# A change to a kernel

A Trainium2 kernel in Tile. Each change is traced through the code before it is run; then its result is given, and at the end why.

## The inputs

From the reference program:

~~~python
D_MODEL = 1024
BATCH = 1
SEQ = 512
DEPTH = 1
SSM_WIDTH = D_MODEL
SSM_GROUP = 16
SSM_GROUPS = SSM_WIDTH // SSM_GROUP
SSM_STATE = 64
SSM_CHUNK = 128
DT_MIN = 1e-3
DT_MAX = 1e-1
HEAD_DIM = 64
HEADS_PER_GROUP = D_MODEL // 128
DILATED_GROUPS = ((128, 1), (512, 4), (2048, 16))
N_DIL = len(DILATED_GROUPS)
ATTN_WIDTH = HEADS_PER_GROUP * HEAD_DIM
QKV_WIDTH = N_DIL * ATTN_WIDTH
ROPE_DIM = HEAD_DIM // 4
ROPE_THETA = 500000.0
Q_BLOCK = 128
NEG_INF = -1e30
EPS = 1e-6
SPLITS = (SSM_WIDTH, SSM_WIDTH, QKV_WIDTH, QKV_WIDTH, QKV_WIDTH, ATTN_WIDTH, D_MODEL, D_MODEL)
IN_WIDTH = sum(SPLITS)
kernel_name = "hybrid_s5_dilated_attn_gated_block"
~~~

The reference program's inputs, by name, type and shape:

~~~text
x: float32 [1, 512, 1024]
positions: int32 [1, 512]
norm_w: float32 [1, 1024]
w_in: float32 [1, 1024, 9216]
lam_re: float32 [1, 64, 64]
lam_im: float32 [1, 64, 64]
log_dt: float32 [1, 64]
b_re: float32 [1, 64, 64, 16]
b_im: float32 [1, 64, 64, 16]
c_re: float32 [1, 64, 16, 64]
c_im: float32 [1, 64, 16, 64]
d_skip: float32 [1, 1024]
w_glu: float32 [1, 1024, 1024]
q_norm_w: float32 [1, 3, 64]
k_norm_w: float32 [1, 3, 64]
w_ssm_out: float32 [1, 1024, 1024]
w_attn_out: float32 [1, 512, 1024]
w_o: float32 [1, 1024, 1024]
~~~

## The kernel

This version passes the check below. Parts that the changes do not touch are left out, as marked.

~~~python
import math
from contextlib import ExitStack
import numpy as np
import concourse.bass as bass
import concourse.tile as tile
from concourse import mybir
from concourse.masks import make_identity
from concourse._compat import with_exitstack
F32 = mybir.dt.float32
F32R = mybir.dt.float32r
I32 = mybir.dt.int32
AF = mybir.ActivationFunctionType
ALU = mybir.AluOpType
AX = mybir.AxisListType
PSUM = bass.MemoryType.PSUM
DRAM = bass.MemoryType.DRAM
P = 128
D = 1024
S = 512
KT = D // P
NB = S // P
G = 64
N = 64
Q = 16
T = 8
C = S // T
NJ = 8
NI = C // NJ
HD = 64
NP = 4
NG = 3
U0, ZS0, Q0, K0, V0, ZA0, RS0, RA0 = 0, 1024, 2048, 3584, 5120, 6656, 7168, 8192
EPS = 1e-6
BIG = 1e30
MAGIC = 12582912.0
# ... lines 36 to 38 left out
GELU_C = 0.7978845608028654
# ... lines 40 to 43 left out
PI_LO = float(np.nextafter(np.float32(math.pi), np.float32(0)))
INV_FREQ = [float(np.float32(np.float64(500000.0) ** np.float64(np.float32(-2.0 * i / 16.0)))) for i in range(8)]
@with_exitstack
def tile_hybrid_block(ctx: ExitStack, tc: tile.TileContext, x, positions, norm_w, w_in, lam_re, lam_im,
# ... lines 48 to 52 left out
    class Traced:
        def __init__(self, eng):
            self.eng = eng
            self.last = None
        def __getattr__(self, name):
            f = getattr(self.eng, name)
            if not callable(f):
                return f
            def call(*a, **k):
                r = f(*a, **k)
                if in_order[0] and name != "dma_start":
                    if self.last is not None:
                        tc.add_manual_dep(r.ins, self.last.ins.name, NOSYNC, reason="in order")
                    self.last = r
                return r
            return call
    NOSYNC = mybir.DependencyInfo(mybir.DependencyClass.NoSync, mybir.DependencyReason.DATA)
    act, dve = Traced(nc.scalar), Traced(nc.vector)
    last = [None]
    class pe:
        @staticmethod
        def matmul(*a, **k):
            last[0] = nc.tensor.matmul(*a, **k)
        @staticmethod
        def transpose(*a, **k):
            last[0] = nc.tensor.transpose(*a, **k)
    def queued():
        return tc.issue_after(last[0].ins)
    dbg = dbg or {}
    cst = ctx.enter_context(tc.tile_pool(name="cst", bufs=1))
    wp = ctx.enter_context(tc.tile_pool(name="wp", bufs=3))
    big = ctx.enter_context(tc.tile_pool(name="big", bufs=1))
    tmp = ctx.enter_context(tc.tile_pool(name="tmp", bufs=6))
    sml = ctx.enter_context(tc.tile_pool(name="sml", bufs=2))
    dram = ctx.enter_context(tc.tile_pool(name="dram", bufs=1, space=DRAM))
    ps_first = ExitStack()
    ps_p = ps_first.enter_context(tc.tile_pool(name="ps_p", bufs=3, space=PSUM))
    ps_g = ps_first.enter_context(tc.tile_pool(name="ps_g", bufs=5, space=PSUM))
    scr_t = big.tile([P, 4096], F32, name="scr", tag="s4")
    scr_o = [0]
    def scr(shape, dtype=F32):
        n = int(np.prod(shape[1:]))
        o = scr_o[0]
        scr_o[0] += n
        assert scr_o[0] <= 4096
        v = scr_t[0:shape[0], o:o + n]
        if len(shape) == 3:
            v = v.rearrange("p (a b) -> p a b", b=shape[2])
        elif len(shape) == 4:
            v = v.rearrange("p (a b c) -> p a b c", b=shape[2], c=shape[3])
        return v if dtype == F32 else v.bitcast(dtype)
    def bank(name):
        return ps_g.tile([P, 512], F32, name=name, tag="g")
    def t2k(name, dtype=F32):
        return tmp.tile([P, 512], dtype, name=name, tag="t2k")
    def split(hi, lo, src, scale=1.0, lo_eng=None):
        e = lo_eng or dve
        act.activation(hi, src, AF.Copy, scale=scale)
        if scale == 1.0:
            e.tensor_tensor(lo, src, hi.bitcast(F32), op=ALU.subtract)
        else:
            e.scalar_tensor_tensor(lo, src, scale, hi.bitcast(F32), op0=ALU.mult, op1=ALU.subtract)
    def rsqrt(y, v, shape, ta, tb, iters=3):
        dve.tensor_scalar(ta.bitcast(I32), v.bitcast(I32), 1, None, op0=ALU.logical_shift_right)
        dve.tensor_scalar(y.bitcast(I32), ta.bitcast(I32), -1.0, float(0x5F3759DF), op0=ALU.mult, op1=ALU.add)
        for _ in range(iters):
            dve.tensor_tensor(ta, y, y, op=ALU.mult)
            dve.scalar_tensor_tensor(tb, ta, -0.5, v, op0=ALU.mult, op1=ALU.mult)
            dve.scalar_tensor_tensor(y, tb, 1.5, y, op0=ALU.add, op1=ALU.mult)
    def mm3(o, lh, ll, rh, rl, first, last):
        pe.matmul(o, lh, rh, start=first, stop=False, skip_group_check=True)
        pe.matmul(o, lh, rl, start=False, stop=False, skip_group_check=True)
        pe.matmul(o, ll, rh, start=False, stop=last, skip_group_check=True)
# ... lines 126 to 128 left out
    def section(w, k0, k1, *cols):
        return [w[0][k0 * P:k1 * P, c:c + n] for c, n in cols]
    def cm_spec(w, c0, kts=KT):
        return (section(w, 0, kts, (c0, P)), kts, P)
    def tok_spec(w, *cols):
        return [(section(w, 4 * h, 4 * h + 4, *cols), 4, 256) for h in range(2)]
    def wide_spec(w, *cols):
        return [(section(w, 2 * h, 2 * h + 2, *cols), 2, 512) for h in range(4)]
# ... lines 137 to 140 left out
    for kind, c in order:
        if kind == "v":
            plan += tok_spec(w_in, (V0 + 512, P), (V0 + 1024, P))
        else:
            plan.append(cm_spec(w_in, {"za": ZA0, "zs": ZS0, "rs": RS0, "ra": RA0, "v0": V0}[kind] + c * P))
    for c in range(KT):
        plan.append(cm_spec(w_glu, c * P))
    for c in range(KT):
        plan.append(cm_spec(w_ssm_out, c * P))
    def head(base, g, hp):
        return (base + g * 512 + hp * P, P)
    for hp in range(NP):
        plan += wide_spec(w_in, head(Q0, 0, hp), head(K0, 0, hp), head(Q0, 1, hp), head(K0, 1, hp))
        if hp == 0:
            plan += tok_spec(w_in, head(Q0, 2, hp), head(K0, 2, hp))
            plan.append(cm_spec(w_in, RA0 + n_ra * P))
        else:
            plan += wide_spec(w_in, head(Q0, 2, hp), head(K0, 2, hp), head(V0, 1, hp), head(V0, 2, hp))
            plan.append(cm_spec(w_in, V0 + hp * P))
    for c in range(n_ra + 1, KT):
        plan.append(cm_spec(w_in, RA0 + c * P))
# ... lines 162 to 166 left out
    def prefetch(n):
        while len(loaded) < min(n, len(plan)):
            loaded.append(load_w(*plan[len(loaded)]))
    def get_w():
        i = taken[0]
        taken[0] += 1
        prefetch(i + 1 + look)
        return loaded[i]
    def load_w(srcs, kts, cols):
        if len(loaded) < len(early):
            raw = early[len(loaded)]
        else:
            raw = wp.tile([P, kts, cols], F32, name="w_raw", tag="w_raw", bufs=2)
            w = cols // len(srcs)
            for i, s in enumerate(srcs):
                sp.dma_start(raw[:, :, i * w:(i + 1) * w], s.rearrange("(k p) c -> p k c", p=P))
        hi = wp.tile([P, kts, cols], F32R, name="w_hi", tag="w_hi")
        lo = wp.tile([P, kts, cols], F32R, name="w_lo", tag="w_lo")
        split(hi, lo, raw, lo_eng=lo_w[0])
        return hi, lo
    def cm_unit(rh, rl, kts=KT):
        hi, lo = get_w()
        ps = ps_p.tile([P, 512], F32, name="pj", tag="pj")
        for k in range(kts):
            mm3(ps, hi[:, k], lo[:, k], rh[:, k], rl[:, k], k == 0, k == kts - 1)
        return ps
    ident = cst.tile([P, P], F32, name="ident")
    make_identity(nc, ident)
    nw8 = big.tile([KT, P], F32, name="nw8", tag="s7a")
    act.dma_start(nw8, norm_w[0].rearrange("(k p) -> k p", p=P))
    nwc = cst.tile([P, KT], F32, name="nwc")
    nps = bank("nps")
    pe.transpose(nps[:, 0:KT], nw8, ident[:KT, :KT])
    dve.tensor_copy(nwc, nps[:, 0:KT])
# ... lines 201 to 206 left out
    x_all = big.tile([P, NB, D], F32, name="x_all", tag="s3")
    x_t = [x_all[:, r] for r in range(NB)]
    xv = x[0].rearrange("(i r) d -> r i d", r=NB)
    early_t = big.tile([P, 4, KT, P], F32, name="w_early", tag="s2")
    early = [early_t[:, i] for i in range(4)]
    H = G // 2
    dd = big.tile([P, 4096], F32, name="dd", tag="s1")
    D1 = dd[:, 0:1024].rearrange("p (a g q) -> p a g q", a=2, g=H)
    BB = dd[:, 2560:4096].rearrange("p (a g q) -> p a g q", a=3, g=H)
# ... lines 216 to 220 left out
    for o, i in moves:
        if prev is None:
            prev = sp.dma_start(o, i)
        else:
            with tc.issue_after(prev.ins):
                n = sp.dma_start(o, i)
            prev = n
    hT_hi = cst.tile([P, KT, S], F32R, name="hT_hi")
    hT_lo = cst.tile([P, KT, S], F32R, name="hT_lo")
# ... lines 230 to 234 left out
    junk = big.tile([P, 2, D], F32, name="junk", tag="s6b")
    def sum_sq(r):
        if r % 2 == 0:
            act.activation(junk[:, 0], x_t[r], AF.Square, accum_out=ss[:, r:r + 1])
        else:
            dve.tensor_tensor_reduce(junk[:, 1], x_t[r], x_t[r], 1.0, 0.0, ALU.mult, ALU.add, ss[:, r:r + 1])
    def scale_x(h):
        w = slice(2 * h, 2 * h + 2)
        dve.tensor_scalar(ms[:, w], ss[:, w], 1.0 / D, EPS, op0=ALU.mult, op1=ALU.add)
        rsqrt(rst[:, w], ms[:, w], [P, 2], ra_[:, w], rb_[:, w])
        dve.tensor_scalar(x_t[2 * h], x_t[2 * h], rst[:, 2 * h:2 * h + 1], None, op0=ALU.mult)
        act.activation(x_t[2 * h + 1], x_t[2 * h + 1], AF.Copy, scale=rst[:, 2 * h + 1:2 * h + 2])
    def turn_x(h):
        for q in range(KT // 2):
            ps = bank("hps")
            pv = ps.rearrange("p (k r i) -> p k r i", k=2, r=2)
            for r in range(2):
# ... lines 252 to 276 left out
    ud = dram.tile([8, Q, 8, T, C], F32, name="ud")
    Xs = big.tile([P, 2, G // 2, NI, NJ], F32, name="Xs", tag="s2")
    Xsv = Xs.rearrange("p a g i j -> p a g (i j)")
    def load_u(j, Uj=None):
        if Uj is None:
            Uj = t2k("Uj")
        sp.dma_start(Uj, ud[j].rearrange("q g s c -> s q g c"))
        return Uj.rearrange("p (g c) -> p g c", g=8)
    def coef(dst, p0, a1, a2, n0, n1, t, eng):
        n, ng = n1 - n0, dst.shape[1]
        sh = [P, ng, n, Q]
        gs = slice(p0, p0 + ng)
        ar = AT[:, 0, gs, n0:n1].unsqueeze(3).broadcast_to(sh)
        ai = AT[:, 1, gs, n0:n1].unsqueeze(3).broadcast_to(sh)
        tv = t[:, 0:ng * n * Q].rearrange("p (g k q) -> p g k q", g=ng, k=n)
        dve.tensor_tensor(dst, a1.unsqueeze(2).broadcast_to(sh), ar, op=ALU.mult)
        eng.tensor_tensor(tv, a2.unsqueeze(2).broadcast_to(sh), ai, op=ALU.mult)
        dve.tensor_tensor(dst, dst, tv, op=ALU.add)
    def u_unit(j, ps=None):
        if ps is None:
            ps = cm_unit(hT_hi, hT_lo)
        uT = t2k("uT")
        act.copy(uT.rearrange("p (h r i j) -> p r j i h", h=2, r=4, i=NI), ps.rearrange("p (r j i h) -> p r j i h", r=4, h=2, i=NI))
        sp.dma_start(ud[j].rearrange("q g s c -> g q (s c)"), uT)
    def w_unit(j):
        ba = ab[j % 2][:, 0:8 * T * Q].rearrange("p (a g k q) -> p a g k q", a=2, g=4, k=T)
        p4 = slice(4 * j, 4 * j + 4)
        for a in range(2):
            coef(ba[:, a], 4 * j, BB[:, 1 + a, p4], BB[:, a, p4], 1, T + 1, ab[2][:, 512 * a:], pool)
        W = big.tile([P, 8, P], F32, name="W", tag=("s6a", "s6b")[j % 2])
        for h in range(2):
            ps = bank("wps")
            for g in range(4):
                pe.transpose(ps[:, g * P:(g + 1) * P], ba[:, h, g].rearrange("p k q -> p (k q)"), ident)
            act.copy(W[:, 4 * h:4 * h + 4].rearrange("p g n -> p (g n)"), ps)
        return W
    def x_unit(j, W):
        Uj = load_u(j)
        ps = bank("xps")
        pv = ps.rearrange("p (a g c) -> p a g c", a=2, g=4)
        for g in range(4):
            for a in range(2):
                for h in range(2):
                    pe.matmul(pv[64 * h:64 * h + 64, a, g, :], W[:, 4 * a + g, 64 * h:64 * h + 64], Uj[:, 2 * g + h, :],
                              start=True, stop=True, skip_group_check=True)
        for a in range(2):
            act.copy(Xsv[:, a, 4 * j:4 * j + 4, NJ:C], pv[:, a, :, 0:C - NJ])
            act.copy(Xsv[:, a, 4 * j:4 * j + 4, 0:NJ], pv[:, a, :, C - NJ:C])
    first = [(get_w(), ps_p.tile([P, 512], F32, name="pj", tag="pj")) for _ in range(3)]
    for h in range(2):
        for (hi, lo), ps in first:
# ... lines 328 to 364 left out
    with tc.issue_after(normed[0].ins), tc.issue_after(normed[1].ins):
# ... lines 366 to 375 left out
        pw = big.tile([G, 2, 9, N], F32, name="pw", tag="s7a")
# ... lines 377 to 395 left out
        tq = big.tile([G, 2, 4, N], F32, name="tq", tag="s7b")
# ... lines 397 to 405 left out
    AT = cst.tile([P, 2, H, 9], F32, name="AT")
    fT = cst.tile([P, 2, H], F32, name="fT")
    pool.memset(AT[:, 0, :, 8:9], 1.0)
    pool.memset(AT[:, 1, :, 8:9], 0.0)
    idg = ident[:G, :G].rearrange("p (m two) -> p two m", two=2)
    ps = bank("atp")
    for i in range(2):
        for k in range(8):
            for h in range(2):
                o = i * 8 * H + (7 - k) * H
                pe.matmul(ps[64 * h:64 * h + 64, o:o + H], pw[:, i, k], idg[:, h], start=True, stop=True,
                          skip_group_check=True)
    pf = bank("ftp")
    for i in range(2):
        for h in range(2):
# ... lines 421 to 425 left out
    A4 = cst.tile([P, 2, 2, H], F32, name="A4")
# ... lines 427 to 431 left out
    abt = big.tile([P, 4096], F32, name="ab", tag="s5")
# ... lines 433 to 441 left out
    def wx(*js):
        for j in js:
            if j < 8:
                Ws[j] = w_unit(j)
            if j > 0:
                x_unit(j - 1, Ws.pop(j - 1))
# ... lines 448 to 450 left out
    sza = cst.tile([P, NP, S], F32, name="sza")
    gd = dram.tile([2, KT, P, S], F32, name="gd")
    def gate_tile():
        return tmp.tile([P, 512], F32, name="th", tag="th", bufs=2)
    def silu2(dst, ps):
        th = gate_tile()
        act.activation(th, ps, AF.Tanh, scale=0.5)
        dve.scalar_tensor_tensor(dst, th, 1.0, ps, op0=ALU.add, op1=ALU.mult)
    def za_unit(c):
        ps = cm_unit(hT_hi, hT_lo)
        silu2(sza[:, c], ps)
    def zs_unit(c):
        ps = cm_unit(hT_hi, hT_lo)
        z = t2k("z")
        silu2(z, ps)
        sp.dma_start(gd[0, c], z)
    def rs_unit(c):
        ps = cm_unit(hT_hi, hT_lo)
        th = gate_tile()
        act.activation(th, ps, AF.Tanh, scale=0.5)
        sp.dma_start(gd[1, c], th)
    rad = dram.tile([KT, P, S], F32, name="rad")
    def ra_unit(c):
        ps = cm_unit(hT_hi, hT_lo)
        th = gate_tile() if c <= n_ra else t2k("th")
        act.activation(th, ps, AF.Tanh, scale=0.5)
        sp.dma_start(rad[c], th)
    pos_i = scr([P, NB], I32)
    pool.dma_start(pos_i, positions[0].rearrange("(i r) -> i r", r=NB))
    with tc.issue_after(normed[0].ins), tc.issue_after(normed[1].ins):
        pos_f = scr([P, NB])
        dve.tensor_copy(pos_f, pos_i)
        ang = scr([P, NB, 8])
        for i in range(8):
            dve.tensor_scalar(ang[:, :, i], pos_f, INV_FREQ[i], None, op0=ALU.mult)
        rsin = scr([P, NB, 8])
        rcos = scr([P, NB, 8])
        sincos(rsin, rcos, ang, [P, NB, 8], "ra")
    colt = scr([P, P])
    pool.iota(colt, pattern=[[1, 4], [4, 32]], base=0, channel_multiplier=0, allow_small_or_imprecise_dtypes=True)
    rowt = scr([P, 1])
    jk = scr([P, P])
    dve.tensor_tensor_reduce(jk, colt, ident, 1.0, 0.0, ALU.mult, ALU.add, rowt)
    maskA = cst.tile([P, 2, P], F32, name="maskA")
    dve.tensor_scalar(maskA[:, 0], colt, rowt, BIG, op0=ALU.is_lt, op1=ALU.mult)
    dve.tensor_scalar(maskA[:, 1], colt, rowt, BIG, op0=ALU.is_gt, op1=ALU.mult)
    maskB = cst.tile([P, 2, P], F32, name="maskB")
    dli = scr([P, P], I32)
    dlf = scr([P, P])
    pool.iota(dli, pattern=[[1, P]], base=128, channel_multiplier=-1)
    dve.tensor_copy(dlf, dli)
    dve.tensor_scalar(maskB[:, 0], dlf, 128.0, BIG, op0=ALU.is_gt, op1=ALU.mult)
    dve.tensor_scalar(dli, dli, 3, None, op0=ALU.bitwise_and)
    dve.tensor_copy(dlf, dli)
    dve.tensor_scalar(maskB[:, 1], dlf, 0.0, BIG, op0=ALU.is_gt, op1=ALU.mult)
    dve.tensor_tensor(maskB[:, 1], maskB[:, 1], maskB[:, 0], op=ALU.max)
    maskA_f = maskA.rearrange("p a k -> p (a k)")
    maskB_f = maskB.rearrange("p a k -> p (a k)")
    with tc.issue_after(normed[0].ins):
        qkw = scr([P, 2, NG, HD])
        pool.dma_start(qkw[:, 0].rearrange("p g d -> p (g d)"),
                     q_norm_w[0].rearrange("g d -> (g d)").unsqueeze(0).to_broadcast([P, NG * HD]))
        pool.dma_start(qkw[:, 1].rearrange("p g d -> p (g d)"),
                     k_norm_w[0].rearrange("g d -> (g d)").unsqueeze(0).to_broadcast([P, NG * HD]))
        dve.tensor_scalar(qkw[:, 0], qkw[:, 0], -0.125, None, op0=ALU.mult)
        wcol = cst.tile([P, NG, 2], F32, name="wcol")
        wps = bank("wcp")
        for g in range(NG):
            for a in range(2):
                wd = sml.tile([1, 2, HD], F32, name="wd", bufs=2)
                pool.tensor_copy(wd, qkw[0:1, a, g].unsqueeze(1).broadcast_to([1, 2, HD]))
                pe.matmul(wps[:, 2 * g + a:2 * g + a + 1], wd.rearrange("p a d -> p (a d)"), ident[0:1, 0:1],
                          start=True, stop=True, skip_group_check=True)
        dve.tensor_copy(wcol.rearrange("p g a -> p (g a)"), wps[:, 0:6])
        pool.memset(wcol[0:16], 1.0)
        pool.memset(wcol[64:80], 1.0)
    tC = cst.tile([P, NG, NB, 2, 16], F32, name="tC")
    tS = cst.tile([P, NG, NB, 2, 16], F32, name="tS")
    for g in range(NG):
        for a in range(2):
            w1 = qkw[:, a, g, 0:8].unsqueeze(1).broadcast_to([P, NB, 8])
            w2 = qkw[:, a, g, 8:16].unsqueeze(1).broadcast_to([P, NB, 8])
            pool.tensor_tensor(tC[:, g, :, a, 0:8], rcos, w1, op=ALU.mult)
            pool.tensor_tensor(tC[:, g, :, a, 8:16], rcos, w2, op=ALU.mult)
            pool.tensor_tensor(tS[:, g, :, a, 0:8], rsin, w2, op=ALU.mult)
            pool.tensor_tensor(tS[:, g, :, a, 8:16], rsin, w1, op=ALU.mult)
    pool.tensor_scalar(tS[:, :, :, :, 0:8], tS[:, :, :, :, 0:8], -1.0, None, op0=ALU.mult)
    def tok_granule():
        pss = [ps_p.tile([P, 512], F32, name="pj", tag="pj") for _ in range(2)]
        for kh in range(2):
            hi, lo = get_w()
            for b in range(2):
                for rr in range(2):
                    r = 2 * b + rr
                    o = pss[b][:, rr * 256:(rr + 1) * 256]
                    for k in range(4):
                        kk = 4 * kh + k
                        mm3(o, hT_hi[:, kk, r * P:(r + 1) * P], hT_lo[:, kk, r * P:(r + 1) * P],
                            hi[:, k], lo[:, k], kh == 0 and k == 0 and rr == 0, kh == 1 and k == 3)
        return pss
    def v0_unit(hp, V):
        ps = cm_unit(hT_hi, hT_lo)
        vt = t2k("vt")
        act.copy(vt.rearrange("p (b r j) -> p r b j", r=4, b=4), ps.rearrange("p (r b j) -> p r b j", r=4, b=4))
        def finish():
            pt = bank("vtp")
            for b in range(NB):
                pe.transpose(pt[:, b * P:(b + 1) * P], vt[:, b * P:(b + 1) * P], ident)
            act.copy(V[:, 0].rearrange("p b c -> p (b c)"), pt)
        return finish
    def v_granule(hp, V):
        pss = tok_granule()
        for b in range(2):
            act.copy(V[:, 1:3, 2 * b:2 * b + 2], pss[b].rearrange("p (r g c) -> p g r c", r=2, g=2))
    def new_v():
        return big.tile([P, NG, NB, P], F32, name="V", tag="s6a")
    scn = big.tile([P, 4096], F32, name="scn", tag="s3")
    A4x = scn[:, 0:1024].rearrange("p (o a m) -> p o a m", o=2, a=2)
    tas = [scn[:, 1024 * i:1024 * i + 1024].rearrange("p (o a m) -> p o a m", o=2, a=2) for i in (1, 2)]
    E = scn[:, 3072:3584].rearrange("p (a m) -> p a m", a=2)
    pwx = scn[:, 3584:3840].rearrange("p (k a g) -> p k a g", k=4, a=2)
    A64 = scn[:, 3840:3968].rearrange("p (o a g) -> p o a g", o=2, a=2)
    n_ta = [0]
    H = G // 2
    def scan_tables():
        dve.tensor_copy(A4x.rearrange("p o a m -> p (o a) m").rearrange("p x (g j) -> p (x g) j", j=NJ),
                        A4.rearrange("p o a g -> p (o a g)").unsqueeze(2).broadcast_to([P, 4 * H, NJ]))
        for k in range(3):
            re, im = (A4[:, 0, 0], A4[:, 1, 0]) if k == 0 else (pwx[:, k - 1, 0], pwx[:, k - 1, 1])
            t = pwx[:, 3]
            dve.tensor_tensor(t[:, 0], re, re, op=ALU.mult)
            dve.tensor_tensor(t[:, 1], im, im, op=ALU.mult)
            dve.tensor_tensor(pwx[:, k, 0], t[:, 0], t[:, 1], op=ALU.subtract)
            dve.scalar_tensor_tensor(pwx[:, k, 1], re, 2.0, im, op0=ALU.mult, op1=ALU.mult)
        for i in range(2):
            dve.tensor_copy(A64[:, i, i], pwx[:, 2, 0])
        dve.tensor_copy(A64[:, 1, 0], pwx[:, 2, 1])
        dve.tensor_scalar(A64[:, 0, 1], pwx[:, 2, 1], -1.0, None, op0=ALU.mult)
    def step(dst, prev, x):
        ta = tas[n_ta[0] % 2]
        n_ta[0] += 1
        sh = [P, 2, 2 * H, NJ]
        dve.tensor_tensor(ta.rearrange("p o a (g j) -> p o (a g) j", j=NJ),
                          prev.rearrange("p a g j -> p (a g) j").unsqueeze(1).broadcast_to(sh),
                          A4x.rearrange("p o a (g j) -> p o (a g) j", j=NJ), op=ALU.mult)
        tv = ta.rearrange("p o a (g j) -> p o a g j", j=NJ)
        dve.tensor_tensor(dst, x, tv[:, :, 0], op=ALU.add)
        dve.tensor_tensor(dst, dst, tv[:, :, 1], op=ALU.add)
    Ev = E.rearrange("p a (g j) -> p a g j", j=NJ)
    def run_end(i):
        step(Ev, Xs[:, :, :, 1] if i == 1 else Ev, Xs[:, :, :, (i + 1) % NI])
    def run_carry(j):
        t = tas[0][:, :, :, 0:H]
        dve.tensor_tensor(t, Ev[:, :, :, j - 1].unsqueeze(1).broadcast_to([P, 2, 2, H]), A64, op=ALU.mult)
        cur = Ev[:, :, :, j]
        for i in range(2):
            dve.tensor_tensor(cur, cur, t[:, :, i], op=ALU.add)
    def run_first():
        S0 = Xs[:, :, :, 0]
        dve.tensor_copy(S0[:, :, :, 1:NJ], Ev[:, :, :, 0:NJ - 1])
        dve.memset(S0[:, :, :, 0:1], 0.0)
    scan_work = [scan_tables]
    scan_work += [lambda i=i: run_end(i) for i in range(1, NI)]
    scan_work += [lambda j=j: run_carry(j) for j in range(1, NJ)]
    scan_work += [run_first]
    scan_work += [lambda i=i: step(Xs[:, :, :, i], Xs[:, :, :, i - 1], Xs[:, :, :, i]) for i in range(1, NI)]
    V = None
    fill = list(order)
    def filler():
        nonlocal V
        kind, c = fill.pop(0)
        if kind == "v0":
            V = new_v()
            v0_unit(0, V)()
        elif kind == "v":
            v_granule(0, V)
        else:
            {"za": za_unit, "zs": zs_unit, "rs": rs_unit, "ra": ra_unit}[kind](c)
    for js in ((1,), (2, 3), (4,), (5, 6), (7, 8)):
        filler()
        wx(*js)
    gT_hi = big.tile([P, KT, S], F32R, name="gT_hi", tag="s3")
    gT_lo = big.tile([P, KT, S], F32R, name="gT_lo", tag="s4")
    Mb = [dd[:, o:o + 1024].rearrange("p (g k) -> p g k", g=8) for o in (0, 1024, 2048)]
    for M in Mb:
        pool.memset(M, 0.0)
    idp = ident.rearrange("p (m two q) -> p two m q", two=2, q=Q)
    def ca_unit(j):
        cn = sml.tile([P, P], F32, name="cn")
        rows = slice(j * P, (j + 1) * P)
        sp.dma_start(cn[:, 0:64], c_re[0].rearrange("g p n -> (g p) n")[rows])
        sp.dma_start(cn[:, 64:128], c_im[0].rearrange("g p n -> (g p) n")[rows])
        ps = bank("cps")
        for i in range(3):
            a = i % 2
            for h in range(2):
                pe.matmul(ps[64 * h:64 * h + 64, 64 * i:64 * i + 64], cn[:, 64 * a:64 * a + 64], idp[:, h],
                          start=True, stop=True, skip_group_check=True)
        p3 = sml.tile([P, 3, 4, Q], F32, name="p3")
        p3f = p3.rearrange("p a g q -> p (a g q)")
        act.copy(p3f[:, 0:64], ps[:, 0:64])
        act.activation(p3f[:, 64:192], ps[:, 64:192], AF.Copy, scale=-1.0)
        ca = ab[j % 3].rearrange("p (a g k q) -> p a g k q", a=2, g=4, k=9)
        for a in range(2):
            coef(ca[:, a], 4 * j, p3[:, a], p3[:, a + 1], 0, 9, abt[:, 3 * nca:], dve)
        dg = sml.tile([Q, 8, Q], F32, name="dg")
        sp.dma_start(dg.rearrange("q g p -> q (g p)"), d_skip[0:1, rows].to_broadcast([Q, P]))
        pool.tensor_tensor(dg, dg, ident[0:Q, 0:Q].unsqueeze(1).broadcast_to([Q, 8, Q]), op=ALU.mult)
        return ca, dg
    def m_unit(j, ca, dg):
        kt = big.tile([Q, 8, T, Q], F32, name="kt", tag=("s7a", "s7b")[j % 2])
        ps = bank("kps")
        for gg in range(8):
            a, b, h, m = gg % 4, gg // 4, gg % 2, gg // 2
            sl = slice(64 * h, 64 * h + 64)
            for c in range(2):
                pe.matmul(ps[32 * a:32 * a + Q, b * P:(b + 1) * P], BB[sl, 1 + c, 4 * j + m, :], ca[sl, c, m, 1:9, :],
                          start=c == 0, stop=c == 1, skip_group_check=True, tile_position=(64 * h, 32 * a))
        kv = kt.rearrange("q (b a) k p -> q a b (k p)", a=4)
        for a in range(4):
            act.copy(kv[:, a], ps[32 * a:32 * a + Q, 0:2 * P].rearrange("q (b m) -> q b m", b=2))
        pool.tensor_tensor(kt[:, :, T - 1, :], kt[:, :, T - 1, :], dg, op=ALU.add)
        M = Mb[j % 3]
        for t in range(T):
            pool.dma_start(M[Q * t:Q * t + Q, :, 0:P - Q * t], kt[:, :, t:].rearrange("q g k p -> q g (k p)"))
        return M
    def y_unit(j, ca, M, Uj):
        ysb = t2k("ysb").rearrange("c (t m) -> c t m", t=4)
        ps = [bank("yps") for _ in range(2)]
        def o(m, h, f):
            return ps[h][64 - 64 * f:128 - 64 * f, m * C:(m + 1) * C]
        for m in range(4):
            for h in range(2):
                for f in range(2):
                    pe.matmul(o(m, h, f), Uj[:, 2 * m + h, :], M[:, 2 * m + h, 64 * f:64 * f + 64], start=m == 0, stop=False,
                              skip_group_check=True)
        for m in range(4):
            for a in range(2):
                for f in range(2):
                    for h in range(2):
                        sl = slice(64 * h, 64 * h + 64)
                        pe.matmul(o(m, h, f), Xsv[sl, a, 4 * j + m], ca[sl, a, m, 4 * f:4 * f + 4, :], start=False,
                                  stop=a == 1, skip_group_check=True)
        yv = ysb.rearrange("c t (m two q) -> c two m t q", two=2, q=Q)
        for h in range(2):
            act.copy(yv[:, h], ps[h][:, 0:256].rearrange("c (m t q) -> c m t q", m=4, t=4))
        return ysb
    def g_unit(j, ysb):
        yT = bank("yT")
        for r in range(NB):
            pe.transpose(yT[:, r * P:(r + 1) * P], ysb[:, NB - 1 - r], ident)
        yv = yT.rearrange("p (r h i j) -> p r j i h", h=2, r=4, i=NI)
        s = t2k("gs")
        sv = s.rearrange("p (r j i h) -> p r j i h", r=4, h=2, i=NI)
        act.copy(sv, yv)
        q = t2k("gq")
        act.activation(q, s, AF.Square, scale=math.sqrt(0.044715))
        dve.scalar_tensor_tensor(q, q, 1.0, s, op0=ALU.add, op1=ALU.mult)
        act.activation(q, q, AF.Tanh, scale=GELU_C)
        dve.scalar_tensor_tensor(q, q, 1.0, s, op0=ALU.add, op1=ALU.mult)
        split(gT_hi[:, j], gT_lo[:, j], q, scale=0.5)
    cas, dgs, Ms, Us, ysbs = {}, {}, {}, {}, {}
    for j in range(3):
        cas[j], dgs[j] = ca_unit(j)
        if j < 2:
            Ms[j] = m_unit(j, cas[j], dgs[j])
    n_scan = 10
    for i in range(n_scan):
        filler()
        for f in scan_work[i * len(scan_work) // n_scan:(i + 1) * len(scan_work) // n_scan]:
            f()
    uss = big.tile([P, 2 * 512], F32, name="uss", tag="s6b")
    for j in range(2):
        Us[j] = load_u(j, uss[:, 512 * (j % 2):512 * (j % 2) + 512])
    for j in range(8):
        if j + 2 < 8:
            Ms[j + 2] = m_unit(j + 2, cas[j + 2], dgs[j + 2])
        filler()
        ysbs[j] = y_unit(j, cas.pop(j), Ms.pop(j), Us.pop(j))
        if j + 3 < 8:
            cas[j + 3], dgs[j + 3] = ca_unit(j + 3)
        if j + 2 < 8:
            Us[j + 2] = load_u(j + 2, uss[:, 512 * (j % 2):512 * (j % 2) + 512])
        if j > 0:
            g_unit(j - 1, ysbs.pop(j - 1))
    if fill:
        filler()
    g_unit(7, ysbs.pop(7))
    while fill:
        filler()
    if "gT" in dbg:
        sp.dma_start(dbg["gT"], gT_hi.bitcast(F32).rearrange("p k s -> p (k s)"))
    def wide_granule(th, tl, mid=None):
        pss = [ps_p.tile([P, 512], F32, name="pj", tag="pj") for _ in range(NB)]
        for kq in range(4):
            if mid:
                mid(kq)
            hi, lo = get_w()
            for r in range(NB):
                for k in range(2):
                    kk = 2 * kq + k
                    mm3(pss[r], th[:, kk, r * P:(r + 1) * P], tl[:, kk, r * P:(r + 1) * P], hi[:, k], lo[:, k],
                        kk == 0, kk == KT - 1)
        if mid:
            mid(4)
        return pss
    def new_raw(i):
        return big.tile([P, NB, 256], F32, name="qraw", tag=("s7a", "s7b")[i])
    def qk_norm(gs, raws, sq):
        n = 4 * len(gs)
        v = sml.tile([P, 32], F32, name="qv", bufs=1)[:, 0:NB * n]
        rstd = sml.tile([P, 32], F32, name="qrstd", bufs=1)[:, 0:NB * n]
        qa = sml.tile([P, 32], F32, name="qa", bufs=1)[:, 0:NB * n]
        qb = sml.tile([P, 32], F32, name="qb", bufs=1)[:, 0:NB * n]
        dve.tensor_scalar(v.rearrange("p (r h) -> p r h", r=NB), sq, 1.0 / HD, EPS, op0=ALU.mult, op1=ALU.add)
        rsqrt(rstd, v, [P, NB * n], qa, qb)
        rs = rstd.rearrange("p (r h) -> p r h", r=NB)
        for i, (g, raw) in enumerate(zip(gs, raws)):
            rv = raw.rearrange("p r (h d) -> p r h d", h=4)
            dve.tensor_tensor(rv, rv, rs[:, :, 4 * i:4 * i + 4].unsqueeze(3).broadcast_to([P, NB, 4, HD]), op=ALU.mult)
            t1 = sml.tile([P, NB * 2, 2, 16], F32, name="rt1", bufs=1)
            t2 = sml.tile([P, NB * 2, 2, 16], F32, name="rt2", bufs=1)
            rh = raw.rearrange("p r (a h d) -> p (r a) h d", a=2, h=2)
            cv = tC[:, g].rearrange("p r a d -> p (r a) d").unsqueeze(2)
            sv = tS[:, g].rearrange("p r a d -> p (r a) d").unsqueeze(2)
            pool.tensor_tensor(t1, rh[:, :, :, 0:16], cv.broadcast_to([P, NB * 2, 2, 16]), op=ALU.mult)
            pool.tensor_tensor(t2[:, :, :, 0:8], rh[:, :, :, 8:16],
                               sv[:, :, :, 0:8].broadcast_to([P, NB * 2, 2, 8]), op=ALU.mult)
            pool.tensor_tensor(t2[:, :, :, 8:16], rh[:, :, :, 0:8],
                               sv[:, :, :, 8:16].broadcast_to([P, NB * 2, 2, 8]), op=ALU.mult)
            pool.tensor_tensor(rh[:, :, :, 0:16], t1, t2, op=ALU.add)
    def qk_turn(g, raw, QT, KA, KB):
        for a in range(2):
            ps = bank("qtp")
            pn = ps.rearrange("p (b r j) -> p r b j", r=4, b=4)
            for r in range(NB):
                o = pn[:, r] if g == 0 else ps[:, r * P:(r + 1) * P]
                pe.transpose(o, raw[:, r, a * P:(a + 1) * P], ident)
            if a == 0 or g == 0:
                parts = [(slice(0, P), QT[0][:, g], QT[1][:, g]) if a == 0 else (slice(0, P), KA[0], KA[1])]
            else:
                parts = [(slice(64 * h, 64 * h + 64), KB[0][64 * h:64 * h + 64, g - 1, h],
                          KB[1][64 * h:64 * h + 64, g - 1, h]) for h in range(2)]
            for sl, hi, lo in parts:
                w = wcol[sl, g, a:a + 1]
                act.activation(hi, ps[sl], AF.Copy, scale=w)
                dve.scalar_tensor_tensor(lo, ps[sl], w, hi.bitcast(F32), op0=ALU.mult, op1=ALU.subtract)
    def squares(sq, src):
        n = src.shape[1]
        s = t2k("qsq")
        act.activation(s[:, 0:n], src, AF.Square)
        sv = s[:, 0:n]
        sv = sv.rearrange("p (h d) -> p h d", d=HD) if len(sq.shape) == 2 else sv.rearrange("p (r h d) -> p r h d", r=2, d=HD)
        dve.tensor_reduce(sq, sv, AX.X, ALU.add)
    def qk_first(mid=None):
        pss = wide_granule(hT_hi, hT_lo, mid)
        raws = [new_raw(0), new_raw(1)]
        sq = sml.tile([P, NB, 8], F32, name="ssq")
        for r in range(NB):
            for i in range(2):
                act.copy(raws[i][:, r], pss[r][:, 256 * i:256 * i + 256])
            squares(sq[:, r], pss[r])
        qk_norm((0, 1), raws, sq)
        return raws
    def qk_second(hp, mid=None):
        pss = wide_granule(hT_hi, hT_lo, mid)
        raw = new_raw(0)
        V = new_v()
        sq = sml.tile([P, NB, 8], F32, name="ssq")[:, :, 0:4]
        for r in range(NB):
            act.copy(raw[:, r], pss[r][:, 0:256])
            squares(sq[:, r], pss[r][:, 0:256])
            act.copy(V[:, 1:3, r], pss[r][:, 256:512].rearrange("p (g c) -> p g c", g=2))
        qk_norm((2,), [raw], sq)
        return raw, V
    def qk_third(mid):
        pss = tok_granule()
        mid()
        raw = new_raw(0)
        sq = sml.tile([P, NB, 8], F32, name="ssq")[:, :, 0:4]
        for b in range(2):
            act.copy(raw[:, 2 * b:2 * b + 2].rearrange("p r c -> p (r c)"), pss[b])
            squares(sq[:, 2 * b:2 * b + 2], pss[b])
        qk_norm((2,), [raw], sq)
        return raw
    def scores(hp, QT, KA, KB):
        Pt = big.tile([P, 2, 2, NB, 256], F32, name="Pt", tag="s3")
        st = sml.tile([P, 2, 2, 2, NB], F32, name="st")
        def soft(h, kind, b, src):
            n0 = P if kind == 0 and b == 0 else 0
            o = Pt[:, h, kind, b, n0:256]
            nm = st[:, kind, 0, h, b:b + 1]
            dve.tensor_tensor_reduce(o, src[:, n0:256], (maskA_f, maskB_f)[kind][:, n0:256], 1.0, 3.0e38,
                                     ALU.add, ALU.min, nm)
            act.activation(o, o, AF.Exp, bias=nm, scale=-1.0, accum_out=st[:, kind, 1, h, b:b + 1])
        for b in range(NB):
            cb = slice(b * P, (b + 1) * P)
            ps = bank("sps")
            pv = ps.rearrange("p (h g k) -> p h g k", h=2, g=2)
            for g in range(2):
                mm3(pv[:, :, g], QT[0][:, 1 + g, cb], QT[1][:, 1 + g, cb], KB[0][:, g, :, cb], KB[1][:, g, :, cb],
                    True, True)
            for h in range(2):
                soft(h, 1, b, ps[:, h * 256:(h + 1) * 256])
        for bb in range(2):
            pss = [bank("sps") for _ in range(2)]
            for i in range(2):
                b = 2 * bb + i
                cb = slice(b * P, (b + 1) * P)
                ks = slice(max(b - 1, 0) * P, (b + 1) * P)
                cols = slice(i * 256 + (P if b == 0 else 0), (i + 1) * 256)
                for n, (x_, y_) in enumerate(((0, 0), (0, 1), (1, 0))):
                    for h in range(2):
                        po = slice(64 * h, 64 * h + 64)
                        pe.matmul(pss[h][:, cols], QT[x_][po, 0, cb], KA[y_][po, ks], start=n == 0, stop=n == 2,
                                  skip_group_check=True)
            for h in range(2):
                for i in range(2):
                    soft(h, 0, 2 * bb + i, pss[h][:, i * 256:(i + 1) * 256])
        sw = sml.tile([P, 2, 2, NB], F32, name="sw")
# ... lines 871 to 873 left out
        d = sml.tile([P, 2, 2, NB], F32, name="sd")
        nm = sml.tile([P, 2, NB], F32, name="snm")
        f = sml.tile([P, 2, 2, NB], F32, name="sf")
        lt = sml.tile([P, 2, NB], F32, name="slt")
# ... lines 878 to 886 left out
        fb = sml.tile([P, 2, NB], F32, name="sfb")
# ... lines 888 to 890 left out
        for h in range(2):
            for kind in range(2):
                for b in range(NB):
                    n0 = P if kind == 0 and b == 0 else 0
                    o = Pt[:, h, kind, b, n0:256]
                    s = d[:, 0, h, b:b + 1] if kind == 0 else fb[:, h, b:b + 1]
                    dve.tensor_scalar(o, o, s, None, op0=ALU.mult)
        return Pt
    def values(hp, Pt, V):
        ot = ps_o.tile([P, 512], F32, name="ot", tag="o")
        ov = ot.rearrange("d (r b j) -> d b r j", r=4, b=4)
        pend = []
        def pv(kind, bb, pts):
            for i in range(2):
                b = 2 * bb + i
                for k in range(2):
                    if kind == 0 and b == 0 and k == 0:
                        continue
                    for h in range(2):
                        po = slice(64 * h, 64 * h + 64)
                        if kind == 0:
                            v = V[:, 0, b - 1 + k, po]
                            o = ov[po, b]
                        else:
                            v = V[:, 1 + k, b, po]
                            o = ot[po, b * P:(b + 1) * P]
                        first = kind == 0 and b == 0
                        pe.matmul(o, v, pts[h][:, (2 * i + k) * P:(2 * i + k + 1) * P], start=first,
                                  stop=kind == 1 and b == NB - 1 and k == 1, skip_group_check=True)
        n = 0
        for kind in range(2):
            for bb in range(2):
                pts = []
                k0 = 1 if kind == 0 and bb == 0 else 0
                for h in range(2):
                    ps = bank("ptp")
                    for i in range(2):
                        for k in range(2):
                            if 2 * i + k < k0:
                                continue
                            pe.transpose(ps[:, (2 * i + k) * P:(2 * i + k + 1) * P],
                                         Pt[:, h, kind, 2 * bb + i, k * P:(k + 1) * P], ident)
                    pt = PT[n % 4]
                    n += 1
                    if h == 0:
                        act.copy(pt[:, k0 * P:], ps[:, k0 * P:])
                    else:
                        dve.tensor_copy(pt[:, k0 * P:], ps[:, k0 * P:])
                    pts.append(pt)
                pend.append((kind, bb, pts))
                if len(pend) > 1:
                    pv(*pend.pop(0))
        pv(*pend.pop(0))
        at = t2k("at")
        dve.scalar_tensor_tensor(at, ot, 0.5, sza[:, hp], op0=ALU.mult, op1=ALU.mult)
        split(aT[:, 0, hp], aT[:, 1, hp], at, lo_eng=pool)
    ps_first.close()
    ps_p = ctx.enter_context(tc.tile_pool(name="ps_p2", bufs=4, space=PSUM))
    ps_g = ctx.enter_context(tc.tile_pool(name="ps_g2", bufs=3, space=PSUM))
    ps_o = ctx.enter_context(tc.tile_pool(name="ps_o", bufs=1, space=PSUM))
    yT_hi = big.tile([P, KT, S], F32R, name="yT_hi", tag="s1")
    yT_lo = big.tile([P, KT, S], F32R, name="yT_lo", tag="s2")
    for c in range(KT):
        z = t2k("zl")
        sp.dma_start(z, gd[0, c])
        gs = t2k("gsum")
        pool.tensor_tensor(gs, gT_hi[:, c].bitcast(F32), gT_lo[:, c].bitcast(F32), op=ALU.add)
        pool.tensor_tensor(z, z, gs, op=ALU.mult)
        ps = cm_unit(gT_hi, gT_lo)
        th = t2k("gth")
        act.activation(th, ps, AF.Tanh, scale=0.5)
        dve.scalar_tensor_tensor(th, th, 1.0, z, op0=ALU.add, op1=ALU.mult)
        split(yT_hi[:, c], yT_lo[:, c], th, scale=0.25)
    m1 = big.tile([P, KT, S], F32, name="m1", tag="s5")
    for c in range(KT):
        r = t2k("rl")
        sp.dma_start(r, gd[1, c])
        ps = cm_unit(yT_hi, yT_lo)
        dve.scalar_tensor_tensor(m1[:, c], r, 1.0, ps, op0=ALU.add, op1=ALU.mult)
    if "m1" in dbg:
        sp.dma_start(dbg["m1"], m1.rearrange("p k s -> p (k s)"))
    qkp = [big.tile([P, 4096], F32R, name="qkp", tag=t) for t in ("s1", "s2")]
    QT = [t[:, 0:1536].rearrange("p (g s) -> p g s", g=NG) for t in qkp]
    KA = [t[:, 1536:2048] for t in qkp]
    KB = [t[:, 2048:4096].rearrange("p (g h s) -> p g h s", g=2, h=2) for t in qkp]
    zf = t2k("zf")
    pool.memset(zf, 0.0)
    for t in KB:
        for g in range(2):
            for h in range(2):
                z = slice(64 - 64 * h, 128 - 64 * h)
                act.copy(t[z, g, h], zf[z])
    QK = (QT, KA, KB)
    ptb = big.tile([P, 4, 512], F32, name="ptb", tag="s6b")
    PT = [ptb[:, i] for i in range(4)]
    aT = big.tile([P, 2, NP, S], F32R, name="aT", tag="s4")
    raws = qk_first()
    def turns():
        for g in range(2):
            qk_turn(g, raws[g], *QK)
    raw = qk_third(turns)
    ra_unit(n_ra)
    qk_turn(2, raw, *QK)
    rals = {}
    for hp in range(NP):
        Pt = scores(hp, *QK)
        if hp < NP - 1:
            raws = qk_first()
            def mid(kq):
                if kq in (2, 3):
                    with queued():
                        qk_turn(kq - 2, raws[kq - 2], *QK)
                if kq == 4:
                    values(hp, Pt, V)
            raw, V_next = qk_second(hp + 1, mid)
            V = V_next
            finv = v0_unit(hp + 1, V)
            qk_turn(2, raw, *QK)
            finv()
        else:
            for c in range(2):
                rals[c] = gate_tile()
                sp.dma_start(rals[c], rad[c])
            for c in range(n_ra + 1, KT - 1):
                ra_unit(c)
            values(hp, Pt, V)
            ra_unit(KT - 1)
    if "aT" in dbg:
        sp.dma_start(dbg["aT"], aT[:, 0].bitcast(F32).rearrange("p k s -> p (k s)"))
    mT_hi = big.tile([P, KT, S], F32R, name="mT_hi", tag="s1")
    mT_lo = big.tile([P, KT, S], F32R, name="mT_lo", tag="s2")
    for cc in range(KT // 2):
        hi, lo = get_w()
        for c2 in range(2):
            c = 2 * cc + c2
            if c in rals:
                th = rals[c]
            else:
                th = t2k("ral")
                sp.dma_start(th, rad[c])
            ps = ps_p.tile([P, 512], F32, name="pj", tag="pj")
            for k in range(NP):
                mm3(ps, hi[:, k, c2 * P:(c2 + 1) * P], lo[:, k, c2 * P:(c2 + 1) * P], aT[:, 0, k], aT[:, 1, k],
                    k == 0, k == NP - 1)
            dve.scalar_tensor_tensor(th, th, 1.0, ps, op0=ALU.add, op1=ALU.mult)
            dve.tensor_tensor(th, th, m1[:, c], op=ALU.add)
            split(mT_hi[:, c], mT_lo[:, c], th, scale=0.5)
    xr = big.tile([P, NB, D], F32, name="xr", tag="s3")
    sp.dma_start(xr, x[0].rearrange("(i r) d -> i r d", r=NB))
    ov = out[0].rearrange("(i r) d -> i r d", r=NB)
    for cc in range(2):
        pss = wide_granule(mT_hi, mT_lo)
        cols = slice(cc * 512, (cc + 1) * 512)
        for r in range(NB):
            ob = t2k("ob")
            dve.tensor_tensor(ob, pss[r], xr[:, r, cols], op=ALU.add)
            sp.dma_start(ov[:, r, cols], ob)
_INS = ["x", "positions", "norm_w", "w_in", "lam_re", "lam_im", "log_dt", "b_re", "b_im", "c_re", "c_im",
        "d_skip", "w_glu", "q_norm_w", "k_norm_w", "w_ssm_out", "w_attn_out", "w_o"]
_OUTS = [((1, 512, 1024), "float32")]
def kernel(**inputs):
    import numpy as _np
    import concourse.bacc as _bacc
    import concourse.tile as _tile
    from concourse import mybir as _mybir
    from concourse.bass_utils import run_bass_kernel_spmd as _run
    nc = _bacc.Bacc("TRN2", target_bir_lowering=False, num_devices=1)
    arrays, args = {}, []
    for name in _INS:
        a = _np.ascontiguousarray(inputs[name])
        arrays[f"in_{name}_dram"] = a
        args.append(nc.dram_tensor(f"in_{name}_dram", a.shape, _mybir.dt.from_np(a.dtype), kind="ExternalInput").ap())
    for i, (shape, dtype) in enumerate(_OUTS):
        dt = _mybir.dt.from_np(_np.dtype(dtype))
        args.append(nc.dram_tensor(f"out_{i}_dram", shape, dt, kind="ExternalOutput").ap())
    with _tile.TileContext(nc, schedule_with_timeline_sim=True) as tc:
        tile_hybrid_block(tc, *args)
    r = _run(nc, [arrays], core_ids=[0])
    got = tuple(r.results[0][f"out_{i}_dram"] for i in range(len(_OUTS)))
    return got[0]
~~~

## The check

Each version is built for the chip and then run in the instruction-level simulator with its race detector on. The run must end, and the outputs must be finite and agree with the reference within bounds. A version can fail by a data race, a semaphore race, a deadlock, NaN or inf, wrong values, a read of memory that it has not written, or a refusal by the build. The simulator fills memory that was never written with NaN and refuses most reads of bytes that still belong to an earlier tile. Tile gives a tile its slot at its first write; tiles of one tag take their slots in the order in which the code first writes them, while other ready work may be reordered; a deadlock over slots is found when the kernel is built.

## Change 1, to the kernel above

~~~diff
--- before.py
+++ after.py
@@ -548,11 +548,11 @@
                         mm3(o, hT_hi[:, kk, r * P:(r + 1) * P], hT_lo[:, kk, r * P:(r + 1) * P],
                             hi[:, k], lo[:, k], kh == 0 and k == 0 and rr == 0, kh == 1 and k == 3)
         return pss
-    def v0_unit(hp, V):
+    def v0_unit(hp):
         ps = cm_unit(hT_hi, hT_lo)
         vt = t2k("vt")
         act.copy(vt.rearrange("p (b r j) -> p r b j", r=4, b=4), ps.rearrange("p (r b j) -> p r b j", r=4, b=4))
-        def finish():
+        def finish(V):
             pt = bank("vtp")
             for b in range(NB):
                 pe.transpose(pt[:, b * P:(b + 1) * P], vt[:, b * P:(b + 1) * P], ident)
@@ -621,7 +621,7 @@
         kind, c = fill.pop(0)
         if kind == "v0":
             V = new_v()
-            v0_unit(0, V)()
+            v0_unit(0)(V)
         elif kind == "v":
             v_granule(0, V)
         else:
@@ -996,17 +996,19 @@
         Pt = scores(hp, *QK)
         if hp < NP - 1:
             raws = qk_first()
+            finv = [None]
             def mid(kq):
-                if kq in (2, 3):
+                if kq == 4:
+                    qk_turn(0, raws[0], *QK)
                     with queued():
-                        qk_turn(kq - 2, raws[kq - 2], *QK)
-                if kq == 4:
+                        finv[0] = v0_unit(hp + 1)
+                    with queued():
+                        qk_turn(1, raws[1], *QK)
                     values(hp, Pt, V)
             raw, V_next = qk_second(hp + 1, mid)
             V = V_next
-            finv = v0_unit(hp + 1, V)
             qk_turn(2, raw, *QK)
-            finv()
+            finv[0](V)
         else:
             for c in range(2):
                 rals[c] = gate_tile()
~~~

### Trace

1. The hunks in order.
   - Hunk 1: `v0_unit(hp, V)` becomes `v0_unit(hp)`, and `finish()` becomes `finish(V)`. It touches one `pj` PSUM tile, one `t2k` tile `vt` and one `g` bank `vtp`. No shape changes.
   - Hunk 2: `filler` calls `v0_unit(0)(V)`.
   - Hunk 3, in the `hp` loop: `finv = [None]` is new. `mid` does nothing at `kq` 2 and 3. At `kq == 4` it runs `qk_turn(0, ...)`, then `v0_unit(hp + 1)` under `queued()`, then `qk_turn(1, ...)` under `queued()`, then `values(hp, Pt, V)`. After `qk_second`, `finv = v0_unit(hp + 1, V)` is gone and `finv[0](V)` replaces `finv()`. Touched: tags `pj` (4 buffers in `ps_p2`), `g` (3 in `ps_g2`), `s7a`, `s7b`, `s6a`, `t2k`, and the weight order of `get_w`.

2. Hunks 1 and 2. Does the first `V` still get the right data? In `filler`, `V = new_v()` runs before `v0_unit(0)(V)`, and `finish` writes `V[:, 0]` through its parameter. The same instructions are traced in the same order. This closes with `act.copy(V[:, 0].rearrange("p b c -> p (b c)"), pt)`.

3. Weight order. Does `v0_unit` in `mid(4)` take the wrong plan entry? The plan for `hp` of 1 to 3 holds four `wide_spec` entries for `qk_first`, four for `qk_second`, then `cm_spec(w_in, V0 + hp * P)`. `wide_granule` calls `get_w()` at `kq` 0 to 3, and `mid(4)` follows the loop. So `v0_unit` takes the ninth entry, which is the right one. Closed.

4. Which `V` does `mid` see? `mid` reads `V` when called, inside `qk_second`. `V = V_next` is assigned after the return, so `values(hp, Pt, V)` gets the old tile, while `finv[0](V)` gets the new one. The naming is right.

5. `raws`. `qk_second` makes `raw = new_raw(0)`, tag `s7a` with one buffer. Its first write, `act.copy(raw[:, r], pss[r][:, 0:256])`, needs `raws[0]` released. That release needs the transposes of `qk_turn(0, raws[0], *QK)`, which now run at `kq == 4` with no `queued()` edge. They depend on `raws[0]` and two `g` banks only, and not on `v0_unit`. This slot can be freed.

6. The `pj` slots at `mid(4)`. `wide_granule` has `pss = [ps_p.tile(...) for _ in range(NB)]`, four tiles, all written by matmuls by the time `kq == 4` is reached. `ps_p` is now `ps_p2` with `bufs=4`. Their readers are traced later, in `qk_second`: for each `r`, `act.copy(raw[:, r], pss[r][:, 0:256])`, `squares(...)` and `act.copy(V[:, 1:3, r], pss[r][:, 256:512]...)`. `v0_unit` calls `cm_unit`, which creates a fifth `pj` tile. Its first matmul therefore needs one of the four `pss` tiles released, and a release depends on all accessors of the tile.
   Question: is that alone fatal? Not necessarily: other ready work may be scheduled ahead, so ACT could copy `pss[0]` out before the fifth tile is written, if those copies do not themselves depend on `v0_unit`. The value of `in_order` at this point is set on lines left out, so any forced ACT order is not used here.

7. Can all accessors of `pss[0]` finish without `v0_unit`? The last is `act.copy(V[:, 1:3, r], ...)`, whose destination is `V = new_v()`, `tag="s6a"` in `big` with `bufs=1`. This copy with `r = 0` is the first write of the new `V`, so it needs the slot of the old `V`. The old `V` is read by `pv` inside `values(hp, Pt, V)`: `v = V[:, 0, b - 1 + k, po]` and `v = V[:, 1 + k, b, po]` feed `pe.matmul(o, v, ...)`. Hence release of `pss[0]` waits for all matmuls of `values(hp, ...)`. The same holds for `pss[1]` to `pss[3]`, since each has a copy into the same new `V`. No other `pj` slot exists.

8. Can `values` run before `v0_unit`? It is outside the `queued()` blocks, so it carries no such edge itself. Its matmuls read `pts`, which are filled from `ps = bank("ptp")`, tag `g`. Tiles of one tag are first written in code order. Ahead of the first `ptp` in that tag stand the two `qtp` banks of `qk_turn(1, raws[1], *QK)`. Those transposes are traced under the second `queued()`, that is `tc.issue_after(last[0].ins)`. At that point `last[0]` is the last matmul of `cm_unit` in `v0_unit`, since `cm_unit` goes through `mm3` and `pe.matmul`. `issue_after` adds a NoSync edge to that matmul from each instruction on the same engine, and the transposes are on TensorE. So the `qtp` writes come after the end of `v0_unit`'s matmuls.

9. The chain for `hp = 0`, put together:
   - the first matmul of `v0_unit(1)` waits for a `pj` slot, so for some `pss[r]` to be released;
   - that waits for `act.copy(V[:, 1:3, r], ...)`, which waits for the old `V`'s slot `s6a`;
   - that waits for the `values(0, ...)` matmuls;
   - those wait for the `ptp` transposes, which follow the `qtp` tiles of `qk_turn(1)` in tag `g`;
   - those wait on the last matmul of `v0_unit(1)`.

   The chain returns to its start. Three `g` buffers do not help, because the order of first writes rather than the number of buffers holds `ptp` back.

10. Did the earlier code have this chain? There `v0_unit(hp + 1, V)` was traced after `qk_second` returned, and `qk_turn(1)` was queued behind a matmul of the `kq = 2` trip. So `values` needed nothing from `v0_unit`. `values` finished, the new `V` got its slot, `pss` drained, and the fifth `pj` tile followed. The new position is what ties the ends together.

11. Remaining places, briefly. The first `queued()` in `mid(4)` adds edges to the last transpose of `qk_turn(0)`, which can run. `vt` from `t2k` is read only by `finv[0](V)` after `qk_turn(2)`. Its tag has six buffers, and the `qsq` and `at` tiles come between. For `hp = 3` the `else` branch is unchanged. Operands and engines are the same as before, so no new operand is illegal.

12. Weighing. Steps 7 to 9 hold for `hp = 0` on every schedule, from slots and edges alone and without the left-out parts of `scores`. No data race or wrong value can show earlier, because the schedule cannot be completed past this point. The forecast is a deadlock over the `pj` and `s6a` slots, most likely found when the kernel is built.

Verdict before the run: it deadlocks (chance of passing: 4 in 100).

### Result

The version deadlocked.

~~~text
DeadlockException: Deadlock detected!
Tile pj_4676 (needed by I-4677, InstMatmult from kernel.py::75) is waiting for a slot of tag 'pj' (without tag= or offset=, a tile's tag is its name) of pool 'ps_p2' (bufs=4); all of that tag's slots are held by pj_4520, pj_4521, pj_4522, pj_4523.
Tile w_hi_5030 (needed by I-5032, InstActivation from kernel.py::62) is waiting for a slot of tag 'w_hi' (without tag= or offset=, a tile's tag is its name) of pool 'wp' (bufs=3); all of that tag's slots are held by w_hi_4592, w_hi_4625, w_hi_4672.
Tile w_raw_5091 (needed by I-5092, InstDMACopy from kernel.py::182) is waiting for a slot of tag 'w_raw' (without tag= or offset=, a tile's tag is its name) of pool 'wp' (bufs=2); all of that tag's slots are held by w_raw_5025, w_raw_5058.
If the tiles on a line above must be live at the same time, raise bufs= for their tag or give some of them another tag.
  line 1068, in kernel: with _tile.TileContext(nc, schedule_with_timeline_sim=True) as tc:
~~~

## Trying a fix

Step 9 found this fault. `pj_4676`, needed by `I-4677`, is its fifth tile; `pj_4520` to `pj_4523` are `pss`, all four slots of `ps_p2`. The `w_hi` and `w_raw` lines are likely weights waiting behind it. The early projection needs a PSUM tile outside `pj`: a `g` bank.

~~~diff
--- before.py
+++ after.py
@@ -185,7 +185,8 @@
         split(hi, lo, raw, lo_eng=lo_w[0])
         return hi, lo
-    def cm_unit(rh, rl, kts=KT):
+    def cm_unit(rh, rl, kts=KT, ps=None):
         hi, lo = get_w()
-        ps = ps_p.tile([P, 512], F32, name="pj", tag="pj")
+        if ps is None:
+            ps = ps_p.tile([P, 512], F32, name="pj", tag="pj")
         for k in range(kts):
             mm3(ps, hi[:, k], lo[:, k], rh[:, k], rl[:, k], k == 0, k == kts - 1)
@@ -549,6 +550,6 @@
                             hi[:, k], lo[:, k], kh == 0 and k == 0 and rr == 0, kh == 1 and k == 3)
         return pss
-    def v0_unit(hp):
-        ps = cm_unit(hT_hi, hT_lo)
+    def v0_unit(hp, ps=None):
+        ps = cm_unit(hT_hi, hT_lo, ps=ps)
         vt = t2k("vt")
         act.copy(vt.rearrange("p (b r j) -> p r b j", r=4, b=4), ps.rearrange("p (r b j) -> p r b j", r=4, b=4))
@@ -1002,5 +1003,5 @@
                     qk_turn(0, raws[0], *QK)
                     with queued():
-                        finv[0] = v0_unit(hp + 1)
+                        finv[0] = v0_unit(hp + 1, bank("v0p"))
                     with queued():
                         qk_turn(1, raws[1], *QK)
~~~

The new bank has the same `[P, 512]` shape and is freed by the copy into `vt`, which needs neither `values` nor the new `V`. Its place in tag `g`, between the `qtp` pairs of `qk_turn(0)` and `qk_turn(1)`, can be served by three slots, and PSUM stays at eight banks. One `t2k` slot is held by `vt` until `finv[0](V)`, leaving five. The left-out weight look-ahead and `in_order` setting are the remaining risk, but tracing order itself can be carried out, so a pass is likely. Chance of passing: 88 in 100.

The patched version passed the check.

The run confirms that the early `v0_unit` builds and agrees with the reference once its PSUM tile comes from tag `g`; the patched version was not run on a chip. The patch cures the fault and keeps the change's order. It gives up one of the three `g` slots to the projection until the copy into `vt`, between the `qtp` pairs. `filler` keeps the `pj` default and needs no mending.

## Why change 1 failed

A slot is freed only after every accessor of its tile, so a unit on which those accessors depend cannot itself wait for that slot. The rule comes from Tile's release of tiles and the first-write order within a tag. Before the change, `v0_unit` was traced after `qk_second` had returned and `values` needed nothing from it, so the full `pj` tag could drain first.

On a chip. The build stops while the instructions are being ordered, so no program exists and nothing reaches a chip.

The trace in hindsight. Steps 7 to 9 decided the case and hold. The message confirms the count of step 6: four `pj` holders and a fifth tile wanted by a matmul. It prints neither of the middle links, `s6a` and `g`; the patched version passes with the unit in the same place and its tile outside `pj`, which agrees with the circle but does not test each link alone. Whether ACT order was also forced, left open in step 6, is not settled by the message.

To carry over. When a unit that takes another slot of a full tag is traced before the accesses that let that tag's holders go, in SBUF or in PSUM, follow each holder's remaining accessors through the slots that they need, and check whether any ordering edge makes that chain wait on the moved unit itself.
